# A change to a kernel

A Trainium2 kernel in Tile. Each change is traced through the code before it is run; then its result is given, and at the end why.

## The inputs

From the reference program:

~~~python
D_MODEL = 1024
BATCH = 1
SEQ = 256
DEPTH = 1
ATTN_HEAD_DIM = 64
ATTN_HEADS = D_MODEL // ATTN_HEAD_DIM
ATTN_KV_HEADS = ATTN_HEADS // 4
ATTN_GROUP = ATTN_HEADS // ATTN_KV_HEADS
WINDOW = 128
MLSTM_HEADS = 8
MLSTM_V_DIM = D_MODEL // MLSTM_HEADS
MLSTM_QK_DIM = MLSTM_V_DIM // 2
MLSTM_CHUNK = 64
CONV_WIDTH = 4
GATE_SOFTCAP = 15.0
D_FF = ((8 * D_MODEL // 3 + 127) // 128) * 128
FFN_RESIDUAL_WEIGHT = 0.5
NORM_EPS = 1e-6
SZ_AQ = ATTN_HEADS * ATTN_HEAD_DIM
SZ_AK = ATTN_KV_HEADS * ATTN_HEAD_DIM
SZ_AV = ATTN_KV_HEADS * ATTN_HEAD_DIM
SZ_MQ = MLSTM_HEADS * MLSTM_QK_DIM
SZ_MK = MLSTM_HEADS * MLSTM_QK_DIM
SZ_MV = MLSTM_HEADS * MLSTM_V_DIM
SZ_MO = MLSTM_HEADS * MLSTM_V_DIM
SZ_MI = MLSTM_HEADS
SZ_MF = MLSTM_HEADS
SZ_GATES = 2 * D_MODEL
F_OFFSET = SPLIT_POINTS[7]
IN_WIDTH = SPLIT_POINTS[8] + SZ_GATES
MEM_TOKENS = 256
EPS = 1e-6
GLA_HEADS = 4
GLA_DK = 64
GLA_DV = 128
GLA_GATE_RANK = 16
GLA_GATE_NORM = 16.0
GLA_CHUNK = 64
MLA_HEADS = 8
MLA_V = 64
def setup_inputs(seed=0):
    out = dict(first_inputs(seed))
    for name, value in second_inputs(seed + 1).items():
        if name != "x":
            out[name + "_2"] = value
    return out
def setup_inputs(seed=0):
    import zlib
    import numpy as np
    out = dict(_drawn_inputs(seed))
    spreads = {}
    factors = {'attn_sinks': 7.427,
     'mlstm_head_norm': 2.941,
     'norm_mix_2': 3.087,
     'gla_gate_b_2': 2.87,
     'gla_out_norm_2': 7.546,
     'mla_q_a_norm_2': 8.0,
     'mla_kv_a_norm_2': 8.0,
     'mla_q_norm_2': 8.0,
     'mla_k_norm_2': 8.0,
     'norm_xa_2': 8.0,
     'norm_mem_2': 8.0,
     'xa_q_norm_2': 8.0,
     'xa_k_norm_2': 8.0,
     'norm_ffn_2': 13.47,
     'ffn_conv_b_2': 18.749}
    for name, (base, spread) in spreads.items():
        noise = np.random.default_rng([zlib.crc32(name.encode()), seed]).standard_normal(out[name].shape)
        drawn = base * np.exp(spread * noise) if base else spread * noise
        out[name] = __import__('jax').numpy.asarray(drawn.astype(out[name].dtype))
    for name, factor in factors.items():
        out[name] = (out[name] * factor).astype(out[name].dtype)
    return out
~~~

## The kernel

This version passes the check below. Parts that the changes do not touch are left out, as marked.

~~~python
import math
from contextlib import ExitStack, contextmanager
import numpy as np
import concourse.bass as bass
import concourse.tile as tile
from concourse import bass_utils, mybir
from concourse.masks import make_identity
F32 = mybir.dt.float32
F32R = mybir.dt.float32r
BF16 = mybir.dt.bfloat16
I32 = mybir.dt.int32
AF = mybir.ActivationFunctionType
# ... lines 13 to 15 left out
P = 128
D = 1024
KD = D // P
T = 256
TB = T // P
EPS = 1e-6
# ... lines 22 to 24 left out
RSQRT_MAGIC = float(0x5F3759DF)
# ... lines 26 to 34 left out
    def t(key, w, cols, kt=KD, k0=0, rows=None):
        out.append((key, w, (k0, kt), np.asarray(cols), rows, "q" if key == "f1g0" else "t"))
    def n(key, w, cols, kt=KD):
        cols = np.asarray(cols)
        for k, kk, _ in n_runs(len(cols), kt):
            out.append((f"{key}.{k}", w, (k, kk), cols, None, "n"))
    def ffn(f, g, u, d):
        for pr in range(KF // 2):
            for a, w in (("g", g), ("u", u)):
                t(f"{f}{a}{pr}", w, r(pr * 256, pr * 256 + 256))
        for dp in range(KD // 2):
            for k0, kt in balanced(KF, 8):
                t(f"{f}d{dp}.{k0}", d, r(dp * 256, dp * 256 + 256), kt, k0)
# ... lines 48 to 105 left out
    for key, _, (k0, kt), cols, _, _ in weight_chunks():
# ... lines 107 to 109 left out
    for key, _, n in column_vectors():
# ... lines 111 to 113 left out
    for key, n in ROWS:
# ... lines 115 to 117 left out
def lay_out(I):
    f = np.float32
    parts = []
    for key, w, (k0, kt), cols, rows, lay in weight_chunks():
# ... lines 122 to 132 left out
    for key, name, n in column_vectors():
# ... lines 134 to 138 left out
    half = 16
# ... lines 140 to 153 left out
class Builder:
    def __init__(self, ctx, tc, I, out):
        self.ctx, self.tc, self.nc, self.I, self.out = ctx, tc, tc.nc, I, out
# ... lines 157 to 164 left out
        self.woff, _, self.coff, self.ncol, self.roff, _ = offsets()
    def n(self, s):
        self.uid += 1
        return f"{s}_{self.uid}"
    def ct(self, shape, name, dt=F32):
        return self.cp.tile(shape, dt, tag=name, name=name)
    def tmp(self, shape, tag, dt=F32, bufs=2):
        return self.tp.tile(shape, dt, tag=tag, name=self.n(tag), bufs=bufs)
    def phase(self, name):
# ... lines 174 to 180 stand in the diff
        return ctx()
    def pm(self):
        return self.mm.tile([P, 512], F32, tag="mm", name=self.n("mm"))
    def pa(self):
        return self.at.tile([P, 512], F32, tag="at", name=self.n("at"))
    def load_x(self):
# ... lines 187 to 190 left out
        raw = self.wp.tile([P, 2048], F32, tag="wr", name=self.n("wr"), bufs=3)
        off, sz = self.woff["f1g0"]
        src = self.I["wts"][off:off + P * sz].rearrange("(p n) -> p n", p=P)
        self.x2 = []
# ... lines 195 to 200 left out
        self.first = raw
    def col(self, name, i=0, w=1):
        r = self.coff[name] + i
        return self.cols[:, r:r + w]
    def row(self, name, a, n, tag, bufs=2):
# ... lines 206 to 211 left out
        self.ident = self.ct([P, P], "ident")
# ... lines 213 to 217 left out
    def consts2(self):
# ... lines 219 to 221 left out
        self.gfm = self.ct([P, 8], "gfm")
        nc.vector.tensor_tensor(self.gfm, self.col("gfin", 0, 8), self.col("gmix2", 0, 8), ALU.mult)
# ... lines 224 to 229 left out
        nc.vector.tensor_tensor(self.gf2, self.col("gfin", 0, 8), self.col("gfin", 0, 8), ALU.mult)
# ... lines 231 to 255 left out
    def wraw(self, key, a=0, n=None):
# ... lines 257 to 259 left out
        raw = self.wp.tile([P, 2048], F32, tag="wr", name=self.n("wr"), bufs=3)
# ... lines 261 to 271 left out
    def wcols(self, key, nt, kt=KD, per=1, early=False):
        out = []
        m = kt * P
        raw = None if early else self.wraw(key)
# ... lines 276 to 287 left out
        mm(ps, wh, xh, start=start, stop=False)
        mm(ps, wh, xl, start=False, stop=False)
        mm(ps, wl, xh, start=False, stop=stop)
    def mm3n(self, ps, xh, xl, wh, wl, start, stop):
        mm = self.nc.tensor.matmul
        mm(ps, xh, wh, start=start, stop=False)
        mm(ps, xh, wl, start=False, stop=False)
        mm(ps, xl, wh, start=False, stop=stop)
    def lin_t(self, key, xh, xl, kt=KD, early=False, order=None):
        hv = self.wcols(key, 2, kt, early=early)
        ps = self.pm()
# ... lines 299 to 303 left out
    def lin_n(self, key, n, xh, xl, kt=KD, pool=None):
        ps = [(pool or self.pm)() for _ in range(TB)]
        for k, kk, runs in n_runs(n, kt):
            raw = self.wraw(f"{key}.{k}")
            for s, m in runs:
                hi, lo = self.halves(raw[:, s * n:(s + m) * n])
                for i in range(m):
                    q = k + s + i
                    for b in range(TB):
                        self.mm3n(ps[b][:, :n], xh[q][:, b * P:b * P + P], xl[q][:, b * P:b * P + P],
                                  hi[:, i * n:i * n + n], lo[:, i * n:i * n + n], q == 0, q == kt - 1)
        return ps
    def xtiles(self, k):
# ... lines 317 to 323 stand in the diff
            for ks in (range(6), range(6, 8)):
                for j in range(2):
                    for k in ks:
# ... lines 327 to 335 stand in the diff
                        self.mm3(ps[j], hl[0][:, j, k, :], hl[1][:, j, k, :], xh[2 * q + k], xl[2 * q + k],
# ... lines 337 to 364 stand in the diff
        for q in range(4):
            dst = acc if q == 0 else self.tmp([P, 2 * T], "z")
            if pool and q < 3:
                eng.tensor_tensor(dst, x2[q], x2[q], ALU.mult)
            else:
                nc.scalar.activation(dst, x2[q], AF.Square)
# ... lines 371 to 380 stand in the diff
            self.nc.tensor.matmul(ps[:, 2 * i + b:2 * i + b + 1], acc[:, b * P:b * P + P], self.one1, start=True, stop=True)
    def rinv_n(self, mean, tag="rN"):
        nc = self.nc
        v = self.tmp([P, TB], tag + "v", bufs=1)
        nc.vector.tensor_scalar(v, mean, EPS, None, ALU.add)
        r = self.tmp([P, TB], tag, bufs=1)
        self.rsqrt(r, v, [P, TB])
        return r, v
    def by_token(self, rn, tag="rB"):
        nc = self.nc
        ps = self.pa()
# ... lines 392 to 398 left out
    def scaled(self, out, ps, r):
        tt = self.nc.vector.tensor_tensor
        if isinstance(ps, list):
            for j in range(2):
# ... lines 403 to 428 stand in the diff
            for pr in range(KF // 2):
                if pr > 1:
                    products(pr)
                pg, pu = pairs.pop(pr)
                s = ft([P, 512], "s", 2)
                if conv:
# ... lines 435 to 448 left out
                avh = ah[:, 2 * pr:2 * pr + 2, :].rearrange("p j t -> p (j t)")
                avl = al[:, 2 * pr:2 * pr + 2, :].rearrange("p j t -> p (j t)")
                nc.scalar.activation(avh, a, AF.Copy)
# ... lines 452 to 457 stand in the diff
                    hv = self.wcols(f"{f}d{dp}.{k0}", 2, kt)
                    for j in range(2):
                        for k in range(kt):
                            q = k0 + k
                            self.mm3(ps[j][:, :T], hv[j][0][:, k, :], hv[j][1][:, k, :], ah[:, q, :], al[:, q, :],
                                     q == 0, q == KF - 1)
                for j in range(2):
                    d = dp * 2 + j
# ... lines 466 to 482 stand in the diff
                ps = early[key] if key in early else self.lin_t(key, xh, xl)
                z = self.tmp([P, 512], "z")
# ... lines 485 to 508 left out
            def scores(p, b, h):
# ... lines 510 to 513 left out
                S = self.tmp([P, 4, T], "S")
# ... lines 515 to 542 left out
            def values(p, b, h, S, po):
                hs = slice(64 * h, 64 * h + 64)
                kv = 2 * p + h
                pTs = []
                for kb in range(b + 1):
                    pt = self.pa()
                    for j in range(4):
                        nc.tensor.transpose(pt[:, j * P:j * P + P], S[:, j, kb * P:kb * P + P], self.ident)
                    pT = self.tmp([P, 512], "z")
                    nc.scalar.activation(pT, pt, AF.Copy)
                    pTs.append(pT)
                for kb in range(b + 1):
                    nc.tensor.matmul(po[hs, :], av[:, kb, kv * 64:kv * 64 + 64], pTs[kb], start=kb == 0, stop=kb == b)
                if h:
                    oh = aoh[:, 4 * p:4 * p + 4, b * P:b * P + P]
                    po3 = po.rearrange("p (j t) -> p j t", j=4)
                    nc.scalar.activation(oh, po3, AF.Copy)
                    nc.vector.tensor_tensor(aol[:, 4 * p:4 * p + 4, b * P:b * P + P], po3, oh.bitcast(F32), ALU.subtract)
# ... lines 561 to 640 left out
            def weights(h):
# ... lines 642 to 646 left out
                W = self.tmp([P, 3 * P], "W")
# ... lines 648 to 654 left out
            def sums(h, W):
                pn = self.pa()
                n1 = P + 1
                nc.tensor.matmul(pn[:, 0:n1], W[:, 0:P], v1[:, 0, h, :], start=True, stop=True)
                nc.tensor.matmul(pn[:, 256:256 + n1], W[:, P:T], v1[:, 0, h, :], start=True, stop=False)
                nc.tensor.matmul(pn[:, 256:256 + n1], W[:, T:3 * P], v1[:, 1, h, :], start=False, stop=True)
                nc.vector.tensor_copy(nu[:, :, h, :], pn.rearrange("p (b v) -> p b v", b=2)[:, :, 0:n1])
                for b in range(TB):
                    jk = self.tmp([P, P], "jk", bufs=1)
                    nc.scalar.activation(jk, nu[:, b, h, 0:P], AF.Square, accum_out=ss[:, b, h:h + 1])
            W = weights(0)
            for h in range(8):
                W2 = weights(h + 1) if h < 7 else None
                sums(h, W)
                W = W2
# ... lines 670 to 685 left out
            for dp in range(4):
                ps = self.lin_t(f"pa{dp}", [aoh[:, k, :] for k in range(8)], [aol[:, k, :] for k in range(8)])
                pg = self.lin_t(f"mg{dp}", xh, xl)
# ... lines 689 to 696 left out
            hl = mt([P, 8, T], "b16l", dt=F32R)
            for dp in range(4):
# ... lines 699 to 702 left out
                oh = hh[:, 2 * dp:2 * dp + 2, :].rearrange("p j t -> p (j t)")
                ol = hl[:, 2 * dp:2 * dp + 2, :].rearrange("p j t -> p (j t)")
                nc.scalar.activation(oh, ps, AF.Copy)
                nc.vector.tensor_tensor(ol, ps, oh.bitcast(F32), ALU.subtract)
            g1 = [mt([P, T], f"aq{d // 4}{d % 4}") for d in range(KD)]
            for dp in range(4):
                pg = self.lin_t(f"mg{4 + dp}", xh, xl)
# ... lines 710 to 717 left out
            for dp in range(4):
# ... lines 719 to 721 left out
                for j in range(2):
                    nc.vector.scalar_tensor_tensor(ym[:, j * T:j * T + T], g1[2 * dp + j], 1.0, ps[:, j * T:j * T + T],
                                                   ALU.add, ALU.mult)
                nc.vector.tensor_tensor(ym, ym, ya[:, 2 * dp:2 * dp + 2, :].rearrange("p j t -> p (j t)"), ALU.add)
                for j in range(2):
                    h_, l_ = gh[:, 2 * dp + j, :], gl[:, 2 * dp + j, :]
                    nc.scalar.activation(h_, ym[:, j * T:j * T + T], AF.Copy)
# ... lines 729 to 739 stand in the diff
        it = lambda shape, tag, dt=F32: self.ip.tile(shape, dt, tag=tag, name=self.n(tag))
        pi_ = it([P, TB], "posi", I32)
# ... lines 742 to 782 left out
    def means_twice(self):
        nc = self.nc
        V = nc.vector
        acc, acw = [self.tmp([P, 2 * T], "g2k", bufs=7) for i in range(2)]
        for q in range(4):
            sq = acc if q == 0 else self.tmp([P, 2 * T], "z")
# ... lines 789 to 797 left out
        ps = self.pa()
# ... lines 799 to 803 left out
        V.tensor_scalar(m, ps[:, 0:4].rearrange("p (i b) -> p i b", i=2), 1.0 / D, None, ALU.mult)
        nc.vector.tensor_scalar(v[:, 0, :], m[:, 0, :], EPS, None, ALU.add)
        nc.vector.scalar_tensor_tensor(v[:, 1, :], v[:, 0, :], EPS, m[:, 1, :], ALU.mult, ALU.add)
        return v
    def mix2(self):
        nc = self.nc
# ... lines 810 to 816 stand in the diff
            ot = lambda shape, tag, dt=F32: op.tile(shape, dt, tag=tag, name=self.n(tag), bufs=1)
# ... lines 818 to 823 stand in the diff
                    ks = ((4, 5, 6, 7), (0, 1, 2, 3))[::1 - 2 * c]
                    for i in range(2):
                        for j in range(4):
                            for k in ks[i]:
                                self.mm3(ps[j][:, :T], hv[j][0][:, k, :], hv[j][1][:, k, :], mh[k], ml[k],
                                         k == ks[0][0], k == ks[1][3])
# ... lines 830 to 835 stand in the diff
        V = nc.vector
        mt = lambda shape, tag, bufs=1, dt=F32: mp.tile(shape, dt, tag=tag, name=self.n(tag), bufs=bufs)
        g2 = lambda shape: mt(shape, "g2k", bufs=7)
        J = lambda t: t.rearrange("p (j t) -> p j t", j=2)
        f512 = lambda t: t.rearrange("p j t -> p (j t)")
        H = 8
        ps = self.lin_n("lat", 432, xh, xl)
# ... lines 843 to 845 left out
        r1n, rN, W = r12[:, 0, :], r12[:, 1, :], v12[:, 1, :]
# ... lines 847 to 850 left out
        ch, cl = [], []
        gains = [self.col("qan", 0), self.col("qan", 1), self.col("kvan")]
        for i in (2, 0, 1):
            pt = self.pa()
            for b in range(TB):
                nc.tensor.transpose(pt[:, b * P:b * P + P], cz[:, b, i * P:i * P + P], self.ident)
            hl = mt([P, 2, T], f"st{i}", dt=F32R)
            h_, l_ = hl[:, 0, :], hl[:, 1, :]
# ... lines 859 to 871 left out
        rs = mt([P, TB], "rs_")
        self.rsqrt(rs, vc[:, 1, :], [P, TB])
        ad = mt([P, 2, TB], "ad")
        fp = mt([P, TB], "fp")
# ... lines 876 to 890 left out
        pt = self.pa()
        for b in range(TB):
            nc.tensor.transpose(pt[:16, b * P:b * P + P], alr[:, b, :], self.ident)
        alT = mt([16, T], "alT")
        nc.scalar.activation(alT, pt[:16, :T], AF.Copy)
        kn = mt([P, TB, H, 96], "kn")
        vv = mt([P, TB, H, 64], "vv")
# ... lines 898 to 904 stand in the diff
            V.tensor_reduce(ssq[:, 1, b, :], s2.rearrange("p (h d) -> p h d", h=H), op=ALU.add, axis=AX.X)
        for c in range(2):
            ps = self.lin_n(f"uq{c}", 384, ch[1:], cl[1:], 2, pool=self.pa)
            for b in range(TB):
                qb = q[:, b, 4 * c:4 * c + 4, :].rearrange("p h d -> p (h d)")
                nc.scalar.activation(qb, ps[b][:, :384], AF.Copy)
# ... lines 911 to 915 left out
        rq, rk = rqk[:, 0], rqk[:, 1]
# ... lines 917 to 928 left out
        pg = self.pa()
# ... lines 930 to 942 left out
        cum = g2([P, 8, 64])
# ... lines 944 to 946 left out
        ec, ei, ee = g2([P, 512]), g2([P, 512]), g2([P, 512])
        nc.scalar.activation(ec, c512, AF.Exp, scale=g16)
# ... lines 949 to 957 stand in the diff
                pt = self.pa()
                for i in range(2):
                    for b in range(TB):
                        nc.tensor.transpose(pt[:96, i * T + b * P:i * T + b * P + P], src[:, b, 2 * hp + i, :], self.ident)
                t = mt([96, 512], name, bufs=2)
                if name == "qT":
                    nc.scalar.activation(t, pt[:96, :], AF.Copy, scale=self.gqk[:96])
                else:
                    V.tensor_copy(t, pt[:96, :])
                qT.append(t)
            qT, kT = qT
            out = []
            for i in range(2):
                h = 2 * hp + i
# ... lines 972 to 978 stand in the diff
                V.tensor_tensor_reduce(S[:, P:3 * P], ps[:, P:3 * P], wm[:, 2 * P:4 * P], rq[:, 1, h:h + 1], -3.0e38, ALU.add, ALU.max, m[:, 1:2])
                V.tensor_scalar(m, m, -1.0, None, ALU.mult)
                l = self.tmp([P, TB], "l2")
                nc.scalar.activation(S[:, 0:P], S[:, 0:P], AF.Exp, bias=m[:, 0:1], accum_out=l[:, 0:1])
                nc.scalar.activation(S[:, P:3 * P], S[:, P:3 * P], AF.Exp, bias=m[:, 1:2], accum_out=l[:, 1:2])
                V.reciprocal(l, l)
                V.tensor_scalar(S[:, 0:P], S[:, 0:P], l[:, 0:1], None, ALU.mult)
                V.tensor_scalar(S[:, P:3 * P], S[:, P:3 * P], l[:, 1:2], None, ALU.mult)
# ... lines 987 to 1000 stand in the diff
                nc.tensor.matmul(po[os, P:T], vv[:, 1, h, :], pT[:, T:3 * P], start=False, stop=True)
            h_ = ot([P, T], f"mlh{hp}", dt=F32R)
            l_ = ot([P, T], f"mll{hp}", dt=F32R)
            nc.scalar.activation(h_, po[:, :T], AF.Copy)
            V.tensor_tensor(l_, po[:, :T], h_.bitcast(F32), ALU.subtract)
            mh[4 + hp], ml[4 + hp] = h_, l_
        S0 = scores(0)
        og = mt([P, TB, 512], "czog")
# ... lines 1009 to 1019 stand in the diff
        for c in range(2):
            V.scalar_tensor_tensor(qz[:, :, :, c, 64 * c:64 * c + 64], ch4(qd, c), 0.125, ch4(ec, c), ALU.mult, ALU.mult)
# ... lines 1022 to 1027 stand in the diff
        kk = self.xa_keys(th, tl, g2)
        pt = self.pm()
        for b in range(TB):
            for j in range(2):
                nc.tensor.transpose(pt[:, b * T + j * P:b * T + j * P + P], gk[:, j * T + b * P:j * T + b * P + P], self.ident)
        keN = g2([P, TB, T])
        nc.scalar.activation(keN.rearrange("p b f -> p (b f)"), pt, AF.Copy)
        pts = [self.pm(), self.pm()]
        for c in range(2):
            for r in range(2):
                for b in range(TB):
                    for j in range(2):
                        hp = slice(64 * r, 64 * r + 64)
# ... lines 1041 to 1046 left out
        for c in range(2):
            cs = slice(64 * c, 64 * c + 64)
            for r in range(2):
                V.tensor_tensor(am[cs, :, :, r, cs], pts[r][cs, 0:T].rearrange("p (b j i) -> p b j i", b=2, j=2),
# ... lines 1051 to 1058 stand in the diff
            b, c2 = c // 2, c % 2
            cs = slice(64 * c2, 64 * c2 + 64)
            pt = self.pm()
            for h in range(4):
                hp = slice(64 * (h % 2), 64 * (h % 2) + 64)
# ... lines 1064 to 1066 left out
            S = mt([P, 2, 2, P], f"st{c}")
            nc.gpsimd.memset(S, 0.0)
            for r in range(2):
                hp = slice(64 * r, 64 * r + 64)
                if c == 0:
                    nc.scalar.activation(S[hp, :, r, :], pt[hp, 0:T].rearrange("p (j v) -> p j v", j=2), AF.Copy)
                else:
                    for j in range(2):
                        d0 = j * T + 64 * c + 63
                        V.scalar_tensor_tensor(S[hp, j, r, :], st[-1][hp, j, r, :], ec[hp, d0:d0 + 1],
                                               pt[hp, j * P:j * P + P], ALU.mult, ALU.add)
            st.append(S)
# ... lines 1079 to 1087 stand in the diff
        for b in range(TB):
            pt = self.pm()
            for j in range(2):
                for c2 in range(2):
                    if b or c2:
                        nc.tensor.matmul(pt[:, j * T:j * T + T], qz[:, j, b, c2, :], st[2 * b + c2][:, j, :, :],
# ... lines 1094 to 1104 left out
        for b in range(TB):
            for h in range(4):
                v = og[:, b, h * P:h * P + P]
                V.scalar_tensor_tensor(v, po[b][:, h * P:h * P + P], grs[:, b, h:h + 1], v, ALU.mult, ALU.mult)
        for hp in range(2):
            pt = self.pa()
            for i in range(2):
                for b in range(TB):
# ... lines 1113 to 1119 stand in the diff
                mh[2 * hp + i], ml[2 * hp + i] = h_, l_
# ... lines 1121 to 1127 stand in the diff
        return raw
    def xa_memory(self):
        nc = self.nc
        raw = self.memory()
        g = self.col("gmem", 0, 8)
        th, tl = [], []
        for d in range(KD):
            h_, l_ = self.xtiles(d)
            v = raw[:, d * T:d * T + T]
            nc.scalar.activation(h_, v, AF.Copy, scale=g[:, d:d + 1])
            nc.vector.scalar_tensor_tensor(l_, v, g[:, d:d + 1], h_.bitcast(F32), ALU.mult, ALU.subtract)
            th.append(h_)
            tl.append(l_)
# ... lines 1141 to 1147 stand in the diff
    def xa_keys(self, th, tl, mt):
        nc = self.nc
        V = nc.vector
        ps = self.lin_n("xk", 512, th, tl)
        ks = self.tmp([P, TB, 4], "ks", bufs=1)
# ... lines 1153 to 1162 left out
    def xa_turn(self, kk, xkT):
        nc = self.nc
        for hp in range(2):
            pt = self.pm()
            for i in range(2):
                for b in range(TB):
                    nc.tensor.transpose(pt[:, i * T + b * P:i * T + b * P + P], kk[b][:, 2 * hp + i, :], self.ident)
            nc.scalar.activation(xkT[:, 2 * hp:2 * hp + 2, :].rearrange("p j t -> p (j t)"), pt, AF.Copy, scale=self.xqk)
    def xa_values(self, th, tl, xv):
# ... lines 1172 to 1185 stand in the diff
            for k in range(KD):
                self.mm3(pq, w[0][:, k, :], w[1][:, k, :], xh[k], xl[k], k == 0, k == KD - 1)
            u = mt([P, T], "u", bufs=3)
# ... lines 1189 to 1280 stand in the diff
def kernel(**inputs):
    import concourse.bacc as bacc
    from concourse.bass_utils import run_bass_kernel_spmd
    nc = bacc.Bacc("TRN2", target_bir_lowering=False, num_devices=1)
    arrays, aps = {}, {}
    for name, a in lay_out(inputs).items():
# ... lines 1287 to 1293 stand in the diff
    return np.ascontiguousarray(o.transpose(2, 1, 0).reshape(1, T, D))
~~~

## The check

Each version is built for the chip and then run in the instruction-level simulator with its race detector on. The run must end, and the outputs must be finite and agree with the reference within bounds. A version can fail by a data race, a semaphore race, a deadlock, NaN or inf, wrong values, a read of memory that it has not written, or a refusal by the build. The simulator fills memory that was never written with NaN and refuses most reads of bytes that still belong to an earlier tile. Tile gives a tile its slot at its first write; tiles of one tag take their slots in the order in which the code first writes them, while other ready work may be reordered; a deadlock over slots is found when the kernel is built. The race detector takes semaphore waits and drains, with what follows from them, as order. Queue order serves between TensorE's matmuls and transposes, except in the row-tile case below; on another engine it does not order a compute instruction's write after an earlier compute instruction's read, whatever the distance. It also counts as data races, when nothing orders them, two engines on one PSUM bank and 32-partition quadrant, reads included; two matmuls from different row tiles of one tiling mode into one bank and quadrant; and two Pool instructions in which different Q7 cores both read or both write the same 16 partitions, the cores being counted from each operand's start partition. A wait on an engine's compute instruction covers its earlier compute instructions. Most reads of SBUF or PSUM bytes last written under another tensor's name are refused, padding included.

## Change 1, to the kernel above

~~~diff
--- before.py
+++ after.py
@@ -174,7 +174,7 @@
         @contextmanager
         def ctx():
             keep = self.tp
-            with self.tc.tile_pool(name=self.n(name), bufs=1) as p:
+            with self.tc.tile_pool(name=self.n(name), bufs=1, reuse_waits="tile") as p:
                 self.tp = p
                 yield p
                 self.tp = keep
@@ -317,7 +317,7 @@
         xh = self.xp.tile([P, T], F32R, tag=f"xh{k}", name=self.n(f"xh{k}"))
         xl = self.xp.tile([P, T], F32R, tag=f"xl{k}", name=self.n(f"xl{k}"))
         return xh, xl
-    def lin_first(self, key, xh, xl, raw=None, gcol=None):
+    def lin_first(self, key, xh, xl, raw=None):
         ps = [self.pa()[:, :T] for _ in range(2)]
         if raw is None:
             hv = self.wcols(key, 2)
@@ -327,9 +327,10 @@
                         self.mm3(ps[j], hv[j][0][:, k, :], hv[j][1][:, k, :], xh[k], xl[k], k == 0, k == 7)
         else:
             for q in range(4):
-                h_, l_ = self.split_x(gcol, (2 * q, 2 * q + 1))
-                xh += h_
-                xl += l_
+                for d in (2 * q, 2 * q + 1):
+                    self.x_done(d)
+                    xh.append(self.halved[d][0])
+                    xl.append(self.halved[d][1])
                 hl = [t[:, :512].rearrange("p (j k c) -> p j k c", j=2, k=2) for t in self.halves(raw[:, q * 512:q * 512 + 512])]
                 for j in range(2):
                     for k in range(2):
@@ -337,28 +338,31 @@
                                  q + k == 0, q + k == 4)
         return ps
     def rsqrt(self, y, v, shape):
-        V = self.nc.vector
-        t = self.tmp(shape, "rs" + "x".join(map(str, shape[1:])), bufs=1)
-        V.tensor_scalar(y.bitcast(I32), v.bitcast(I32), -0.5, RSQRT_MAGIC, ALU.mult, ALU.add)
-        V.tensor_tensor(t, y, y, ALU.mult)
-        V.scalar_tensor_tensor(t, t, -3.0 / 16.0, v, ALU.mult, ALU.mult)
-        V.scalar_tensor_tensor(y, t, 9.0 / 16.0, y, ALU.add, ALU.mult)
-        V.tensor_tensor(t, y, y, ALU.mult)
-        V.scalar_tensor_tensor(t, t, 64.0 / 9.0, v, ALU.mult, ALU.mult)
-        V.scalar_tensor_tensor(t, t, -10.0 / 3.0, t, ALU.add, ALU.mult)
-        V.scalar_tensor_tensor(y, t, 5.0, y, ALU.add, ALU.mult)
-    def split_x(self, gcol, ds=range(KD)):
-        nc = self.nc
-        xh, xl = [], []
-        for d in ds:
-            h, l = self.xtiles(d)
-            g = gcol[:, d:d + 1]
-            nc.scalar.activation(h, self.x[d], AF.Copy, scale=g)
-            nc.vector.scalar_tensor_tensor(l, self.x[d], g, h.bitcast(F32), ALU.mult, ALU.subtract)
-            xh.append(h)
-            xl.append(l)
-        return xh, xl
-    def means(self, x2, tag, pool=False):
+        G = self.nc.gpsimd
+        t, p = [self.tmp(shape, f"rs{i}" + "x".join(map(str, shape[1:])), bufs=1) for i in range(2)]
+        G.tensor_scalar(y.bitcast(I32), v.bitcast(I32), -0.5, RSQRT_MAGIC, ALU.mult, ALU.add)
+        G.tensor_tensor(t, y, y, ALU.mult)
+        G.tensor_tensor(t, t, v, ALU.mult)
+        G.tensor_scalar(t, t, -3.0 / 16.0, 9.0 / 16.0, ALU.mult, ALU.add)
+        G.tensor_tensor(y, t, y, ALU.mult)
+        G.tensor_tensor(t, y, y, ALU.mult)
+        G.tensor_tensor(t, t, v, ALU.mult)
+        G.tensor_scalar(p, t, 64.0 / 9.0, -10.0 / 3.0, ALU.mult, ALU.add)
+        G.tensor_tensor(t, p, t, ALU.mult)
+        G.tensor_scalar(t, t, 64.0 / 9.0, 5.0, ALU.mult, ALU.add)
+        G.tensor_tensor(y, t, y, ALU.mult)
+    def then(self, gcol, tiles=None):
+        self.gcol, self.gtiles, self.halved = gcol, tiles or self.xtiles, {}
+    def x_done(self, d):
+        nc = self.nc
+        h, l = self.gtiles(d)
+        g = self.gcol[:, d:d + 1]
+        nc.scalar.activation(h, self.x[d], AF.Copy, scale=g)
+        nc.vector.scalar_tensor_tensor(l, self.x[d], g, h.bitcast(F32), ALU.mult, ALU.subtract)
+        self.halved[d] = h, l
+    def split_x(self):
+        return [[self.halved[d][i] for d in range(KD)] for i in range(2)]
+    def squares(self, x2, pool=False):
         nc = self.nc
         acc = self.tmp([P, 2 * T], "acc2", bufs=1)
         eng = nc.gpsimd if pool else nc.vector
@@ -371,10 +375,12 @@
             if q:
                 (eng if q < 3 else nc.vector).tensor_tensor(acc, acc, dst, ALU.add)
         nc.vector.tensor_tensor(acc[:, :T], acc[:, :T], acc[:, T:], ALU.add)
+        return acc
+    def mean(self, acc, tag):
         ps = self.pa()
         self.sums(ps, 0, acc)
         v = self.tmp([P, TB], tag, bufs=1)
-        nc.vector.tensor_scalar(v, ps[:, :TB], 1.0 / D, None, ALU.mult)
+        self.nc.vector.tensor_scalar(v, ps[:, :TB], 1.0 / D, None, ALU.mult)
         return v
     def sums(self, ps, i, acc):
         for b in range(TB):
@@ -403,26 +409,33 @@
                 tt(out[:, j, :], ps[j], r, ALU.mult)
         else:
             tt(out, ps.rearrange("p (j t) -> p j t", j=2), self.bc2(r), ALU.mult)
-    def ffn(self, f, gname, half, conv=False, last=False, first=False, mem=False):
+    def ffn(self, f, half, nxt=None, conv=False, last=False, first=False, mem=False):
         nc = self.nc
         x = self.x
         J = lambda t: t.rearrange("p (j t) -> p j t", j=2)
         with self.phase("ffn") as fp:
             ft = lambda shape, tag, bufs=1, dt=F32: fp.tile(shape, dt, tag=tag, name=self.n(tag), bufs=bufs)
-            gcol = self.col(gname, 0, 8)
-            xh, xl = ([], []) if first else self.split_x(gcol)
+            xh, xl = ([], []) if first else self.split_x()
             ah = ft([P, KF, T], "ah", dt=F32R)
             al = ft([P, KF, T], "al", dt=F32R)
             pairs = {}
             def products(pr):
                 if pr == 0:
-                    pg = self.lin_first(f"{f}g{pr}", xh, xl, self.first if first else None, gcol)
+                    pg = self.lin_first(f"{f}g{pr}", xh, xl, self.first if first else None)
                 else:
                     pg = self.lin_t(f"{f}g{pr}", xh, xl)
                 pairs[pr] = pg, self.lin_t(f"{f}u{pr}", xh, xl, early=first and pr == 0)
+            if not first:
+                acc = self.squares(self.x2)
             products(0)
-            rN, _ = self.rinv_n(self.means(self.x2, "ms", pool=first))
+            if first:
+                acc = self.squares(self.x2, True)
+            rN, _ = self.rinv_n(self.mean(acc, "ms"))
             products(1)
+            if first:
+                self.ip = fp
+                self.consts2()
+                self.rope_tables()
             r = self.by_token(rN)
             rh = ft([P, T], "rh")
             nc.vector.tensor_scalar(rh, r, 0.5 if half else 1.0, None, ALU.mult)
@@ -452,6 +465,8 @@
                 nc.vector.tensor_tensor(avl, a, avh.bitcast(F32), ALU.subtract)
             if mem:
                 self.xa_norm()
+            if nxt is not None:
+                self.then(nxt)
             for dp in range(KD // 2):
                 ps = [self.pm(), self.pm()]
                 for k0, kt in balanced(KF, 8):
@@ -466,17 +481,20 @@
                     y = ft([P, T], "dy", 2)
                     nc.vector.tensor_tensor(y, ps[j][:, :T], rh, ALU.mult)
                     nc.vector.tensor_tensor(x[d], x[d], y, ALU.add)
+                    if nxt is not None:
+                        self.x_done(d)
                     if last:
                         nc.sync.dma_start(self.out[:, d, :], x[d])
     def mix(self):
         nc = self.nc
         x = self.x
         J = lambda t: t.rearrange("p (j t) -> p j t", j=2)
-        xh, xl = self.split_x(self.col("gmix", 0, 8))
+        xh, xl = self.split_x()
         with self.phase("mix") as mp:
             mt = lambda shape, tag, bufs=1, dt=F32: mp.tile(shape, dt, tag=tag, name=self.n(tag), bufs=bufs)
+            acc = self.squares(self.x2)
             early = {"aq00": self.lin_first("aq00", xh, xl), "aq01": self.lin_t("aq01", xh, xl)}
-            rN, _ = self.rinv_n(self.means(self.x2, "ms"))
+            rN, _ = self.rinv_n(self.mean(acc, "ms"))
             early["aq10"] = self.lin_t("aq10", xh, xl)
             rB = self.by_token(rN)
             def biased(key, bias, names):
@@ -729,11 +747,13 @@
                     nc.vector.tensor_tensor(l_, ym[:, j * T:j * T + T], h_.bitcast(F32), ALU.subtract)
                     mh.append(h_)
                     ml.append(l_)
+            self.then(self.col("gff2", 0, 8))
             for dp in range(4):
                 ps = self.lin_t(f"wo{dp}", mh, ml)
                 for j in range(2):
                     d = 2 * dp + j
                     nc.vector.scalar_tensor_tensor(x[d], ps[:, j * T:j * T + T], 0.5, x[d], ALU.mult, ALU.add)
+                    self.x_done(d)
     def rope_tables(self):
         nc = self.nc
         V = nc.vector
@@ -810,7 +830,7 @@
         x = self.x
         V = nc.vector
         J = lambda t: t.rearrange("p (j t) -> p j t", j=2)
-        xh, xl = self.split_x(self.gfm)
+        xh, xl = self.split_x()
         gf = self.col("gfin", 0, 8)
         mh, ml = [None] * 8, [None] * 8
         with self.phase("mixo") as op:
@@ -818,6 +838,7 @@
             with self.phase("mix2") as mp:
                 mem = self.mix2_heads(mp, ot, xh, xl, mh, ml)
             with self.phase("xa") as mp:
+                self.then(self.col("gxa", 0, 8), lambda d: [mp.tile([P, T], F32R, tag=f"x{s}{d}", name=self.n("xm")) for s in "hl"])
                 for c in range(2):
                     hv = self.wcols(f"wo2{2 * c}", 2) + self.wcols(f"wo2{2 * c + 1}", 2)
                     ps = [(self.pm, self.pa)[c]() for _ in range(4)]
@@ -830,6 +851,7 @@
                     for j in range(4):
                         d = 4 * c + j
                         V.scalar_tensor_tensor(x[d], x[d], gf[:, d:d + 1], ps[j][:, :T], ALU.mult, ALU.add)
+                        self.x_done(d)
                 self.xa(mp, *mem)
     def mix2_heads(self, mp, ot, xh, xl, mh, ml):
         nc = self.nc
@@ -898,7 +920,7 @@
         q = mt([P, TB, H, 96], "q")
         ssq = mt([P, 2, TB, H], "ssq")
         rqk = mt([P, 2, TB, H], "rqk")
-        pk = self.lin_n("uk", 512, ch[:1], cl[:1], 1)
+        pk = self.lin_n("uk", 512, ch[:1], cl[:1], 1, pool=self.pa)
         for b in range(TB):
             s2 = self.tmp([P, 512], "z")
             nc.scalar.activation(s2, pk[b], AF.Square)
@@ -949,9 +971,6 @@
         nc.scalar.activation(ei, c512, AF.Exp, scale=-g16)
         V.tensor_tensor(ee.rearrange("p (c t) -> p c t", t=64), cum[:, :, 63:64].to_broadcast([P, 8, 64]), cum, ALU.subtract)
         nc.scalar.activation(ee, ee, AF.Exp, scale=g16)
-        ps = self.lin_n("uv", 512, ch[:1], cl[:1], 1)
-        for b in range(TB):
-            nc.scalar.activation(vv[:, b, :, :].rearrange("p h d -> p (h d)"), ps[b], AF.Copy, scale=rs[:, b:b + 1])
         def scores(hp):
             qT = []
             for name, src in (("qT", q), ("kT", kn)):
@@ -972,7 +991,7 @@
                 ps = self.pa()
                 nc.tensor.matmul(ps[:, 0:P], qT[:, i * T:i * T + P], kT[:, i * T:i * T + P], start=True, stop=True)
                 nc.tensor.matmul(ps[:, P:3 * P], qT[:, i * T + P:i * T + T], kT[:, i * T:i * T + T], start=True, stop=True)
-                S = mt([P, 3 * P], "S2", bufs=4)
+                S = mt([P, 3 * P], "S2", bufs=3)
                 m = self.tmp([P, TB], "m2")
                 wm = self.wmask.rearrange("p a k -> p (a k)")
                 V.tensor_tensor_reduce(S[:, 0:P], ps[:, 0:P], wm[:, P:2 * P], rq[:, 0, h:h + 1], -3.0e38, ALU.add, ALU.max, m[:, 0:1])
@@ -987,14 +1006,17 @@
                 out.append(S)
             return out
         def values(hp, Ss):
-            po = self.pm()
+            pTs = []
             for i in range(2):
-                h, S = 2 * hp + i, Ss[i]
                 pt = self.pa()
                 for k in range(3):
-                    nc.tensor.transpose(pt[:, k * P:k * P + P], S[:, k * P:k * P + P], self.ident)
+                    nc.tensor.transpose(pt[:, k * P:k * P + P], Ss[i][:, k * P:k * P + P], self.ident)
                 pT = mt([P, 3 * P], "pT2", bufs=2)
                 nc.scalar.activation(pT, pt[:, :3 * P], AF.Copy)
+                pTs.append(pT)
+            po = self.pa()
+            for i in range(2):
+                h, pT = 2 * hp + i, pTs[i]
                 os = slice(64 * i, 64 * i + 64)
                 nc.tensor.matmul(po[os, 0:P], vv[:, 0, h, :], pT[:, 0:P], start=True, stop=True)
                 nc.tensor.matmul(po[os, P:T], vv[:, 0, h, :], pT[:, P:T], start=True, stop=False)
@@ -1009,11 +1031,9 @@
         ps = self.lin_n("og", 512, xh, xl)
         for b in range(TB):
             nc.scalar.activation(og[:, b, :], ps[b], AF.Copy, scale=rN[:, b:b + 1])
-        S1 = scores(1)
-        gv = mt([P, TB, 512], "gv")
-        ps = self.lin_n("gv", 512, xh, xl)
-        for b in range(TB):
-            nc.scalar.activation(gv[:, b, :], ps[b], AF.Copy, scale=rN[:, b:b + 1])
+        ps = self.lin_n("uv", 512, ch[:1], cl[:1], 1)
+        for b in range(TB):
+            nc.scalar.activation(vv[:, b, :, :].rearrange("p h d -> p (h d)"), ps[b], AF.Copy, scale=rs[:, b:b + 1])
         qz = mt([P, 2, TB, 2, P], "qz")
         nc.gpsimd.memset(qz, 0.0)
         ch4 = lambda t, c: t.rearrange("p (j b c t) -> p j b c t", j=2, b=2, c=2)[:, :, :, c, :]
@@ -1022,6 +1042,11 @@
         ki = g2([P, 512])
         V.tensor_tensor(ki, gk, ei, ALU.mult)
         V.tensor_tensor(gk, gk, ee, ALU.mult)
+        S1 = scores(1)
+        gv = mt([P, TB, 512], "gv")
+        ps = self.lin_n("gv", 512, xh, xl)
+        for b in range(TB):
+            nc.scalar.activation(gv[:, b, :], ps[b], AF.Copy, scale=rN[:, b:b + 1])
         th, tl = self.xa_memory()
         values(0, S0)
         xkT = ot([P, 4, T], "xkT")
@@ -1051,8 +1076,6 @@
                                 self.tri[cs, None, None, cs].to_broadcast([64, TB, 2, 64]), ALU.mult)
         S2 = scores(2)
         values(1, S1)
-        xv = ot([P, TB, 512], "xv")
-        self.xa_values(th, tl, xv)
         self.xa_turn(kk, xkT)
         st = [None]
         for c in range(3):
@@ -1079,9 +1102,9 @@
         S3 = scores(3)
         values(2, S2)
         for b in range(TB):
-            th = g2([P, 512])
-            nc.scalar.activation(th, og[:, b, :], AF.Tanh, scale=0.5)
-            V.scalar_tensor_tensor(og[:, b, :], th, 1.0, og[:, b, :], ALU.add, ALU.mult)
+            tn = g2([P, 512])
+            nc.scalar.activation(tn, og[:, b, :], AF.Tanh, scale=0.5)
+            V.scalar_tensor_tensor(og[:, b, :], tn, 1.0, og[:, b, :], ALU.add, ALU.mult)
         gss = mt([P, TB, 4], "gss")
         grs = mt([P, TB, 4], "grs")
         po = []
@@ -1113,7 +1136,8 @@
                     h = 2 * hp + i
                     nc.tensor.transpose(pt[:, i * T + b * P:i * T + b * P + P], og[:, b, h * P:h * P + P], self.ident)
             for i in range(2):
-                h_, l_ = self.xtiles(2 * hp + i)
+                h_ = ot([P, T], f"glh{2 * hp + i}", dt=F32R)
+                l_ = ot([P, T], f"gll{2 * hp + i}", dt=F32R)
                 src = pt[:, i * T:i * T + T]
                 nc.scalar.activation(h_, src, AF.Copy, scale=self.hglan)
                 V.scalar_tensor_tensor(l_, src, self.hglan, h_.bitcast(F32), ALU.mult, ALU.subtract)
@@ -1121,7 +1145,7 @@
         r1 = self.bc2(self.by_token(r1n, "r1"))
         for t in self.x2:
             V.tensor_tensor(J(t), J(t), r1, ALU.mult)
-        return xkT, xv
+        return xkT, th, tl
     def memory(self):
         raw = self.wp.tile([P, 2048], F32, tag="wr", name=self.n("wr"), bufs=3)
         self.nc.sync.dma_start(raw, self.I["memt"].rearrange("p d t -> p (d t)"))
@@ -1141,7 +1165,7 @@
         return th, tl
     def xa_norm(self):
         raw = self.memory()
-        rm, vm = self.rinv_n(self.means([raw[:, q * 512:q * 512 + 512] for q in range(4)], "msm"), "rm")
+        rm, vm = self.rinv_n(self.mean(self.squares([raw[:, q * 512:q * 512 + 512] for q in range(4)]), "msm"), "rm")
         self.rm, self.vm = self.ct([P, TB], "rmem"), self.ct([P, TB], "vmem")
         self.nc.vector.tensor_copy(self.rm, rm)
         self.nc.vector.tensor_scalar(self.vm, vm, P * EPS, None, ALU.mult)
@@ -1172,14 +1196,15 @@
         pv = self.lin_n("xv", 512, th, tl)
         for b in range(TB):
             self.nc.scalar.activation(xv[:, b, :], pv[b], AF.Copy, scale=self.rm[:, b:b + 1])
-    def xa(self, mp, xkT, xv):
+    def xa(self, mp, xkT, th, tl):
         nc = self.nc
         V = nc.vector
         x = self.x
         mt = lambda shape, tag, bufs=1, dt=F32: mp.tile(shape, dt, tag=tag, name=self.n(tag), bufs=bufs)
-        xh, xl = self.split_x(self.col("gxa", 0, 8))
-        vx = self.means(self.x2, "ms")
-        V.tensor_scalar(vx, vx, P * EPS, P * EPS * EPS, ALU.mult, ALU.add)
+        xh, xl = self.split_x()
+        self.then(self.col("gffn3", 0, 8))
+        acc = self.squares(self.x2)
+        us, sqs, rqs, Ss, pTs, oh, ol = [], [], [], [], [], [], []
         def query(h):
             (w,) = self.wcols(f"xq{h}", 1)
             pq = self.pm()[:, :T]
@@ -1189,92 +1214,118 @@
             nc.scalar.activation(u, pq, AF.Copy)
             sq = mt([P, T], "usq", bufs=2)
             nc.scalar.activation(sq, pq, AF.Square)
+            us.append(u)
+            sqs.append(sq)
+        def norm(h):
             pr = self.pa()
-            self.sums(pr, 0, sq)
+            self.sums(pr, 0, sqs[h])
             v = mt([P, TB], "vq", bufs=2)
             V.tensor_tensor(v, pr[:, 0:TB], vx, ALU.add)
             rq = mt([P, TB], f"rq{h}")
             self.rsqrt(rq, v, [P, TB])
-            return u, rq
-        def scores(h, u, rq):
+            rqs.append(rq)
+        def scores(h):
             ps = self.pa()
             for b in range(TB):
-                nc.tensor.matmul(ps[:, b * T:b * T + T], u[:, b * P:b * P + P], xkT[:, h, :], start=True, stop=True)
+                nc.tensor.matmul(ps[:, b * T:b * T + T], us[h][:, b * P:b * P + P], xkT[:, h, :], start=True, stop=True)
             m = mt([P, TB], "m", bufs=4)
             V.tensor_reduce(m, ps.rearrange("p (b k) -> p b k", b=2), op=ALU.max, axis=AX.X)
-            V.scalar_tensor_tensor(m, m, -1.0, rq, ALU.mult, ALU.mult)
+            V.scalar_tensor_tensor(m, m, -1.0, rqs[h], ALU.mult, ALU.mult)
             S = mt([P, TB, T], "S", bufs=4)
             l = mt([P, TB], "l", bufs=4)
             for b in range(TB):
-                nc.scalar.activation(S[:, b, :], ps[:, b * T:b * T + T], AF.Exp, scale=rq[:, b:b + 1],
+                nc.scalar.activation(S[:, b, :], ps[:, b * T:b * T + T], AF.Exp, scale=rqs[h][:, b:b + 1],
                                      bias=m[:, b:b + 1], accum_out=l[:, b:b + 1])
             V.reciprocal(l, l)
             for b in range(TB):
                 V.tensor_scalar(S[:, b, :], S[:, b, :], l[:, b:b + 1], None, ALU.mult)
-            return S
-        def values(h, S):
+            Ss.append(S)
+        def turn(h):
             pt = self.pa()
             for kb in range(TB):
                 for b in range(TB):
-                    nc.tensor.transpose(pt[:, kb * T + b * P:kb * T + b * P + P], S[:, b, kb * P:kb * P + P], self.ident)
+                    nc.tensor.transpose(pt[:, kb * T + b * P:kb * T + b * P + P], Ss[h][:, b, kb * P:kb * P + P], self.ident)
             pT = mt([P, 512], "pT", bufs=4)
             nc.scalar.activation(pT, pt, AF.Copy)
+            pTs.append(pT)
+        def values(h):
             po = self.pa()
             for kb in range(TB):
-                nc.tensor.matmul(po[:, :T], xv[:, kb, h * P:h * P + P], pT[:, kb * T:kb * T + T], start=kb == 0, stop=kb == 1)
+                nc.tensor.matmul(po[:, :T], xv[:, kb, h * P:h * P + P], pTs[h][:, kb * T:kb * T + T], start=kb == 0, stop=kb == 1)
             h_ = mt([P, T], f"oh{h}", dt=F32R)
             l_ = mt([P, T], f"ol{h}", dt=F32R)
             nc.scalar.activation(h_, po[:, :T], AF.Copy)
             V.tensor_tensor(l_, po[:, :T], h_.bitcast(F32), ALU.subtract)
             oh.append(h_)
             ol.append(l_)
-        def out(c, ps, hv, todo):
+        def out(ps, hv, todo):
             for k, j in todo:
                 self.mm3(ps[j][:, :T], hv[j][0][:, k, :], hv[j][1][:, k, :], oh[k], ol[k], k == 0, k == 3)
-        oh, ol = [], []
-        q0 = query(0)
-        q1 = query(1)
-        S0 = scores(0, *q0)
-        q2 = query(2)
-        S1 = scores(1, *q1)
-        q3 = query(3)
-        values(0, S0)
-        S2 = scores(2, *q2)
-        values(1, S1)
-        S3 = scores(3, *q3)
+        query(0)
+        query(1)
+        vx = self.mean(acc, "ms")
+        V.tensor_scalar(vx, vx, P * EPS, P * EPS * EPS, ALU.mult, ALU.add)
+        norm(0)
+        scores(0)
+        query(2)
+        norm(1)
+        scores(1)
+        query(3)
+        turn(0)
+        norm(2)
+        scores(2)
+        xv = mt([P, TB, 512], "xv")
+        self.xa_values(th, tl, xv)
+        values(0)
+        turn(1)
+        norm(3)
+        scores(3)
+        values(1)
         hv = self.wcols("xo0", 4, 4, per=2)
         ps = [self.pm() for _ in range(4)]
-        out(0, ps, hv, [(k, j) for k in range(2) for j in range(4)])
-        values(2, S2)
-        out(0, ps, hv, [(2, j) for j in range(4)])
-        values(3, S3)
-        out(0, ps, hv, [(3, j) for j in range(4)])
+        out(ps, hv, [(0, j) for j in range(4)])
+        turn(2)
+        out(ps, hv, [(1, j) for j in range(4)])
+        values(2)
+        turn(3)
+        out(ps, hv, [(2, j) for j in range(4)])
+        values(3)
+        out(ps, hv, [(3, j) for j in range(4)])
         for j in range(4):
             V.tensor_tensor(x[j], ps[j][:, :T], x[j], ALU.add)
+            self.x_done(j)
         hv = self.wcols("xo1", 4, 4, per=2)
         ps = [self.pa() for _ in range(4)]
-        out(1, ps, hv, [(k, j) for j in range(4) for k in range(4)])
+        out(ps, hv, [(k, j) for j in range(4) for k in range(4)])
         for j in range(4):
             V.tensor_tensor(x[4 + j], ps[j][:, :T], x[4 + j], ALU.add)
+            self.x_done(4 + j)
 STAGES = ("ffn1", "mix", "ffn2", "mix2", "ffn3")
 def program(tc, I, out, stages=STAGES):
     with ExitStack() as ctx:
         B = Builder(ctx, tc, I, out)
         B.consts()
         B.load_x()
+        gain = lambda name: B.col(name, 0, 8)
+        B.then(gain({"ffn1": "g1", "mix": "gmix", "ffn2": "gff2", "ffn3": "gffn3"}.get(stages[0], "gfin")))
         if "ffn1" in stages:
-            B.ffn("f1", "g1", True, first=True)
-        with tc.tile_pool(name="init", bufs=1) as B.ip:
-            B.consts2()
-            B.rope_tables()
+            B.ffn("f1", True, gain("gmix"), first=True)
+        else:
+            with B.phase("init") as B.ip:
+                B.consts2()
+                B.rope_tables()
+            if stages[0] == "mix2":
+                B.then(B.gfm)
+            for d in range(KD):
+                B.x_done(d)
         if "mix" in stages:
             B.mix()
         if "ffn2" in stages:
-            B.ffn("f2", "gff2", True, mem=True)
+            B.ffn("f2", True, B.gfm, mem=True)
         if "mix2" in stages:
             B.mix2()
         if "ffn3" in stages:
-            B.ffn("f3", "gffn3", False, conv=True, last=True)
+            B.ffn("f3", False, conv=True, last=True)
         else:
             for q in range(4):
                 B.nc.sync.dma_start(out[:, 2 * q:2 * q + 2, :], B.x2[q].rearrange("p (j t) -> p j t", j=2))
@@ -1287,7 +1338,7 @@
         arrays[f"in_{name}"] = a
         aps[name] = nc.dram_tensor(f"in_{name}", a.shape, mybir.dt.from_np(a.dtype), kind="ExternalInput").ap()
     out = nc.dram_tensor("out_0", (P, KD, T), F32, kind="ExternalOutput").ap()
-    with tile.TileContext(nc) as tc:
+    with tile.TileContext(nc, schedule_with_timeline_sim=True) as tc:
         program(tc, aps, out)
     r = run_bass_kernel_spmd(nc, [arrays], core_ids=[0])
     o = np.asarray(r.results[0]["out_0"])
~~~

### Trace

1. The diff, hunk by hunk.
 - `phase` pools gain `reuse_waits="tile"`.
 - `lin_first` takes its halves from `x_done`/`halved` (tags `xh{k}`, `xl{k}`).
 - `rsqrt` moves from Vector to GpSimd, with two temporaries `rs0…`, `rs1…`.
 - `split_x` becomes `then`/`x_done`/`split_x`; `means` becomes `squares` (tag `acc2`) and `mean` (one `at` bank).
 - `ffn` takes `nxt`, calls `squares` earlier, and runs `consts2` and `rope_tables` inside ffn1's pool. `mix` does its x halves in the `wo` loop.
 - `mix2`: the gxa halves go to `xh{d}`/`xl{d}` in the xa pool. `uk` uses `at` banks, `uv` moves after `og`, `S1` and `gv` move after `ki`, `S2` drops from 4 to 3 slots, `values` puts `po` in `at`, `th` becomes `tn`, the GLA output goes to `glh`/`gll`, and `xv` moves to `xa`.
 - `xa` is split into query, norm, scores, turn and values. `program` reorders the constants. The `TileContext` gets a flag.

2. `rsqrt` arithmetic. Old: with w = y²v, the first step is y(−3/16·w + 9/16). New: `t` = y², `t` = t·v, `t` = −3/16·t + 9/16, y = t·y: equal. Second step, old: a = 64/9·w, t = (a − 10/3)·a, y = (t + 5)·y. New: `p` = 64/9·w − 10/3, `t` = p·w, then 64/9·t + 5, giving a(a − 10/3) + 5. Equal again, with `t` still holding w when `p*t` is formed because `p` has its own tile.

3. Are `rsqrt` operands legal on GpSimd? The Trainium skill's PSUM page says GpSimd cannot touch PSUM. In `rinv_n`, `v` is a `tmp` tile; in `xa`, `v` is `mt` "vq", written by Vector from `pr`; `vc[:, 1, :]` comes from `means_twice`-style SBUF tiles. Printed callers are SBUF. Every printed operand starts at partition 0 with P rows, so each Q7 core meets only its own 16 partitions. The int32 seed uses fp32 constants as before, and two Newton-like steps absorb a rounding difference. Other callers are left out.

4. Who writes `halved` before each read? Program: `B.then(g1)` after `consts` and `load_x`. ffn1, q=0: `x_done(0)`, `x_done(1)`, appended to `xh`; q=3 gives 6, 7; eight entries. Then `then(nxt)` with gmix before the down loop, `x_done(d)` for d=0..7 after `x[d]` is added. `mix` reads it by `split_x()`. `mix` then sets gff2 and calls `x_done(d)` in the `wo` loop; ffn2 reads. ffn2 gets `B.gfm`, made by `consts2` inside ffn1; `mix2` reads. The wo2 loop does gxa; `xa` reads, sets gffn3, and `x_done(0..7)` follows the two output halves; ffn3 reads. Every gain matches the old call.

5. Does an `x_done` take an `xh{k}` slot that is still read later in code? In ffn the last reads of `xh` are the products of the last pair, before the down loop. In `mix` they are `mg{4+dp}`, before `wo`. In `mix2`, `lat`, `gk`, `gq`, `og`, `gv` read `xh`, all before `xa_memory()` takes `xtiles`. The memory halves `th`, `tl` now live until `xa_values` inside `xa`. Is a new `xtiles` written first? The GLA outputs now use `glh`/`gll`, and the gxa halves use `mp.tile`. The next xp writer is `x_done(0)` after `xo0`, later than `xa_values`. The loop that reused the name `th` now uses `tn`, so the returned `th` is the list. No clash even with one slot.

6. S2 with 3 slots: can it deadlock? S0 takes tiles 1, 2; S1 takes 3, 4. Tile 4 is first written by `tensor_tensor_reduce` and needs tile 1 free, whose last readers are the transposes of `Ss[0]` in `values(0, S0)`, later in code. Do those depend on tile 4? They need `ident`, tile 1 and `pt`, an `at` bank. Between, `at` order is the qT turn, the kT turn, ps(i=0), ps(i=1), then `pt`. ps(i=1) is written by matmuls before tile 4 and is held by it; `xa` holds four `at` tiles at once, so at least four banks exist, and `pt` gets another. The transposes are ready and may run ahead. Tile 1 is then free and tile 4 goes on.
 Middle: S2 heads take tiles 5, 6; 5 needs tile 2 (values(0)), 6 needs tile 3, read in `values(1)` i=0. Same shape. Last: 7 needs 4 (values(1)), 8 needs 5, read in `values(2)` i=0. No cycle, since each wait on a transpose later in code (tiles 4, 6 and 8) is on the first `pt` alone.

7. `values` itself: two `pt` and one `po` in `at`; each `pt` is released by its ACT copy to `pT2` (2 slots, both held to the matmuls, then free). With ps(i=1) held, `pt0`, `pt1`, `po` make four; `pt0` frees anyway. In `po`, the 0:P group ends before the P:T group starts with `start=True`; its bits are not needed again. Head i=1 writes quadrants 2 and 3. `vv` is now written by the moved `uv` block, ahead of `values(0)`.

8. `uv` moved later: it reads `ch[0]`, tag `st2`, and the state tile of tag `st2` is first written at c=2, after `values(1)`. `rs` has its own tag `rs_`. The `g2k` allocations keep their relative order, since moved blocks (`S1`, `gv`, `uv`) allocate none. `uk` in `at`: two banks, read by the loop before `uq0` takes two and again for `kn` after `uq1`, so `uk` and `uq0` hold four together.

9. `xa` slots. `usq` has 2: query(2) needs `sqs[0]`, read in `norm(0)` earlier; query(3) needs `sqs[1]`, read in `norm(1)` earlier. `u` has 3: query(3) needs `us[0]`, read in `scores(0)` earlier. `vx` is assigned before `norm(0)`; `acc2` is not retaken before `mean`. `xa_values` takes two `mm` banks, copied out before `xo0` takes four. `out` k=0 follows values(0), k=1 values(1), k=2 values(2), k=3 values(3): `oh[k]` exists each time. Then `xo1` takes four `at` banks with no other `at` work pending after it.

10. ffn1's bodies: pair 0 holds two `at` and one `mm`, pair 1 two `mm`; `by_token` and the mean take an `at` each in turn. The tables are written to `ct` tiles or the ffn pool. Their lines are mostly left out, so tag clashes and bank use there cannot be settled. `squares` on GpSimd touches SBUF only.

11. Space: xa gains 16 KiB of x halves and 4 KiB of `xv`, after the mix2 pool has closed. mixo gains 8 − 4 = 4 KiB, mix2 loses 1.5 KiB for S2. The total cannot be formed from the printed lines. What `reuse_waits` does to cross-phase reuse is not printed.

12. Weighing: no printed line fails. The riskiest new access is tile 4 of `S2`, closed by the transposes of `Ss[0]`, which depend on nothing behind it; next is the long life of `th`/`tl`, closed by `glh`/`gll` and the xa-pool halves. The rest is the unseen space total and the builder options. The forecast is a pass.

Verdict before the run: it passes the check (chance of passing: 73 in 100).

### Result

The version passed the check.

## Why change 1 passed

A near version was refused by the build:

~~~text
ValueError: I-284: Engine Pool is invalid for TensorScalarPtr instruction. Must be DVE. A scalar_tensor_tensor runs only on the Vector engine (DVE), and the compiler refuses the program. Use nc.vector.scalar_tensor_tensor
  line 1296, in program: B.ffn("f1", "g1", True, first=True)
  line 430, in ffn: rN, _ = self.rinv_n(self.mean(acc, "ms"))
  line 389, in rinv_n: self.rsqrt(r, v, [P, TB])
  line 344, in rsqrt: V.scalar_tensor_tensor(t, t, -3.0 / 16.0, v, ALU.mult, ALU.mult)
~~~

From that version to this one (the hunks that bear on the fault; 17 others are left out):

~~~diff
--- before.py
+++ after.py
@@ -338,25 +339,28 @@
         return ps
     def rsqrt(self, y, v, shape):
-        V = self.nc.gpsimd
-        t = self.tmp(shape, "rs" + "x".join(map(str, shape[1:])), bufs=1)
-        V.tensor_scalar(y.bitcast(I32), v.bitcast(I32), -0.5, RSQRT_MAGIC, ALU.mult, ALU.add)
-        V.tensor_tensor(t, y, y, ALU.mult)
-        V.scalar_tensor_tensor(t, t, -3.0 / 16.0, v, ALU.mult, ALU.mult)
-        V.scalar_tensor_tensor(y, t, 9.0 / 16.0, y, ALU.add, ALU.mult)
-        V.tensor_tensor(t, y, y, ALU.mult)
-        V.scalar_tensor_tensor(t, t, 64.0 / 9.0, v, ALU.mult, ALU.mult)
-        V.scalar_tensor_tensor(t, t, -10.0 / 3.0, t, ALU.add, ALU.mult)
-        V.scalar_tensor_tensor(y, t, 5.0, y, ALU.add, ALU.mult)
-    def split_x(self, gcol, ds=range(KD), tiles=None):
-        nc = self.nc
-        xh, xl = [], []
-        for d in ds:
-            h, l = (tiles or self.xtiles)(d)
-            g = gcol[:, d:d + 1]
-            nc.scalar.activation(h, self.x[d], AF.Copy, scale=g)
-            nc.vector.scalar_tensor_tensor(l, self.x[d], g, h.bitcast(F32), ALU.mult, ALU.subtract)
-            xh.append(h)
-            xl.append(l)
-        return xh, xl
+        G = self.nc.gpsimd
+        t, p = [self.tmp(shape, f"rs{i}" + "x".join(map(str, shape[1:])), bufs=1) for i in range(2)]
+        G.tensor_scalar(y.bitcast(I32), v.bitcast(I32), -0.5, RSQRT_MAGIC, ALU.mult, ALU.add)
+        G.tensor_tensor(t, y, y, ALU.mult)
+        G.tensor_tensor(t, t, v, ALU.mult)
+        G.tensor_scalar(t, t, -3.0 / 16.0, 9.0 / 16.0, ALU.mult, ALU.add)
+        G.tensor_tensor(y, t, y, ALU.mult)
+        G.tensor_tensor(t, y, y, ALU.mult)
+        G.tensor_tensor(t, t, v, ALU.mult)
+        G.tensor_scalar(p, t, 64.0 / 9.0, -10.0 / 3.0, ALU.mult, ALU.add)
+        G.tensor_tensor(t, p, t, ALU.mult)
+        G.tensor_scalar(t, t, 64.0 / 9.0, 5.0, ALU.mult, ALU.add)
+        G.tensor_tensor(y, t, y, ALU.mult)
+    def then(self, gcol, tiles=None):
+        self.gcol, self.gtiles, self.halved = gcol, tiles or self.xtiles, {}
+    def x_done(self, d):
+        nc = self.nc
+        h, l = self.gtiles(d)
+        g = self.gcol[:, d:d + 1]
+        nc.scalar.activation(h, self.x[d], AF.Copy, scale=g)
+        nc.vector.scalar_tensor_tensor(l, self.x[d], g, h.bitcast(F32), ALU.mult, ALU.subtract)
+        self.halved[d] = h, l
+    def split_x(self):
+        return [[self.halved[d][i] for d in range(KD)] for i in range(2)]
     def squares(self, x2, pool=False):
         nc = self.nc
~~~

The easiest place to break was `rsqrt`, which moves from `self.nc.vector` to `self.nc.gpsimd`. The rule that decides comes from the build message: a `scalar_tensor_tensor` runs only on the Vector engine.

The near version put `V = self.nc.gpsimd` over the old body. It was refused at `V.scalar_tensor_tensor(t, t, -3.0 / 16.0, v, ALU.mult, ALU.mult)`, the first of five such calls. This version splits all five. That call becomes `G.tensor_tensor(t, t, v, ALU.mult)` and the multiply half of `G.tensor_scalar(t, t, -3.0 / 16.0, 9.0 / 16.0, ALU.mult, ALU.add)`. The body holds only `tensor_scalar` and `tensor_tensor`.

The values survive because `p` is a separate tile. `t` still holds y²·v at `G.tensor_tensor(t, p, t, ALU.mult)`, and 64/9·t + 5 then equals the old a(a − 10/3) + 5. The `scalar_tensor_tensor` in `x_done` is issued from `nc.vector`.

The skill's PSUM rule for GpSimd also holds at the calls whose operands are printed: `rinv_n` and `norm` pass SBUF tiles. The tile `vc`, passed by a third printed call in `mix2_heads`, is made in left-out lines.

On a chip. No chip run of this version is shown, and a pass in the simulator leaves that open.

The trace in hindsight. The forecast was right. Steps 2 and 3 come nearest to the deciding place: the algebra recounts correctly and the printed operands are in SBUF. Step 3 asks whether the operands are legal on GpSimd but tests only memory, partitions and the seed's arithmetic, never whether each instruction form may run on Pool, which is what the near version failed on.

Step 3 guesses at `vc` ("means_twice-style SBUF tiles"), and steps 10 and 11 rest on left-out lines. The pass settles, for the checker, the space total, the tables built in ffn1's pool, the three `S2` slots and the builder options. What those options do remains unprinted.

To carry over. When arithmetic moves from the Vector engine to GpSimd, check each instruction form against what Pool may run, as well as where its operands live. Where a fused call is split, check that every value still needed keeps its own tile.
